# Rework of the first phase: context norm squares and sums spread around the first modulation tile, and the rope/lambda tables built in three parts

A Trainium2 kernel in Tile, reviewed for correctness before it was run.

## The reference

~~~python
import math
import jax, jax.numpy as jnp
from jax import lax
import numpy as np
D_MODEL = 2048
BATCH = 1
SEQ = 256
DEPTH = 1
CTX_LEN = 256
GRID_W = 64
ATTN_HEADS = 8
ATTN_HEAD_DIM = 64
ATTN_VALUE_DIM = 2 * ATTN_HEAD_DIM
ATTN_WIDTH = ATTN_HEADS * ATTN_VALUE_DIM
QK_WIDTH = 2 * ATTN_HEADS * ATTN_HEAD_DIM
ROPE_THETA = 10000.0
Q_BLOCK = 128
POOL_WINDOWS = (2, 4, 8, 16)
POOL_GROUPS = len(POOL_WINDOWS)
POOL_WIDTH = D_MODEL // 2
POOL_GROUP_DIM = POOL_WIDTH // POOL_GROUPS
N_BRANCHES = 2
D_FF = 4 * D_MODEL
EPS = 1e-6
Q_OFF = 0
K_OFF = Q_OFF + QK_WIDTH
V_OFF = K_OFF + QK_WIDTH
P_OFF = V_OFF + ATTN_WIDTH
G_OFF = P_OFF + POOL_WIDTH
IN_WIDTH = G_OFF + N_BRANCHES * D_MODEL
kernel_name = "hybrid_diffattn_pool_dit_layer"
def rmsnorm(x, w):
    xf = x.astype(jnp.float32)
    y = xf * lax.rsqrt(jnp.mean(xf * xf, axis=-1, keepdims=True) + EPS)
    return (y * w.astype(jnp.float32)).astype(x.dtype)
def modulate(x, w, shift, scale):
    return rmsnorm(x, w) * (1 + scale) + shift
def split_qk(t):
    B, L, _ = t.shape
    return t.reshape(B, L, 2 * ATTN_HEADS, ATTN_HEAD_DIM).transpose(0, 2, 1, 3)
def split_v(t):
    B, L, _ = t.shape
    return t.reshape(B, L, ATTN_HEADS, ATTN_VALUE_DIM).transpose(0, 2, 1, 3)
def axial_rope(x, row, col):
    half = x.shape[-1] // 2
    inv_freq = ROPE_THETA ** (-jnp.arange(0, half, 2, dtype=jnp.float32) / half)
    def rot(xa, pos):
        ang = pos.astype(jnp.float32)[:, None] * inv_freq[None, :]
        cos, sin = jnp.cos(ang), jnp.sin(ang)
        x1, x2 = xa[..., : half // 2], xa[..., half // 2:]
        return jnp.concatenate([x1 * cos - x2 * sin, x1 * sin + x2 * cos], axis=-1)
    xf = x.astype(jnp.float32)
    out = jnp.concatenate([rot(xf[..., :half], row), rot(xf[..., half:], col)], axis=-1)
    return out.astype(x.dtype)
def diff_attention(q, k, v, lam):
    B, _, Lq, dh = q.shape
    Lk = k.shape[2]
    nblk = Lq // Q_BLOCK
    qb = q.reshape(B, 2 * ATTN_HEADS, nblk, Q_BLOCK, dh).transpose(2, 0, 1, 3, 4)
    scale = dh ** -0.5
    def block(qi):
        s = jnp.einsum('bhqd,bhkd->bhqk', qi, k, preferred_element_type=jnp.float32) * scale
        p = jax.nn.softmax(s, axis=-1).reshape(B, ATTN_HEADS, 2, Q_BLOCK, Lk)
        a = (p[:, :, 0] - lam * p[:, :, 1]).astype(v.dtype)
        return jnp.einsum('bhqk,bhkd->bqhd', a, v)
    o = lax.map(block, qb)
    return o.transpose(1, 0, 2, 3, 4).reshape(B, Lq, ATTN_HEADS, ATTN_VALUE_DIM)
def multiscale_pool(u, pool_w, pool_scale):
    B, L, _ = u.shape
    uf = u.astype(jnp.float32)
    cs = jnp.pad(jnp.cumsum(uf, axis=1), ((0, 0), (1, 0), (0, 0)))
    t = jnp.arange(L)
    outs = []
    for g, w in enumerate(POOL_WINDOWS):
        sl = slice(g * POOL_GROUP_DIM, (g + 1) * POOL_GROUP_DIM)
        lo = jnp.clip(t - w // 2, 0, L)
        hi = jnp.clip(t + w - w // 2, 0, L)
        csg = cs[..., sl]
        mean = (csg[:, hi] - csg[:, lo]) / (hi - lo).astype(jnp.float32)[None, :, None]
        outs.append(mean - uf[..., sl])
    d = jnp.stack(outs, axis=2).astype(u.dtype)
    y = jnp.einsum('blgc,gcd->blgd', d, pool_w).reshape(B, L, POOL_WIDTH)
    return y * pool_scale
def token_mixer(q, k_all, v_all, pool_in, gate_logits, lam, lam_init, subln_w,
                pool_w, pool_scale, w_a_up, w_b_up, w_o):
    B, L = pool_in.shape[:2]
    heads = diff_attention(q, k_all, v_all, lam)
    heads = rmsnorm(heads, subln_w) * (1.0 - lam_init)
    y_a = heads.reshape(B, L, ATTN_WIDTH) @ w_a_up
    y_b = multiscale_pool(pool_in, pool_w, pool_scale) @ w_b_up
    g = jax.nn.sigmoid(gate_logits.astype(jnp.float32)).astype(y_a.dtype)
    g_a, g_b = g[..., :D_MODEL], g[..., D_MODEL:]
    return (g_a * y_a + g_b * y_b) @ w_o
def sq_relu_mlp(h, w1, w2):
    return jnp.square(jax.nn.relu(h @ w1)) @ w2
def setup_inputs(seed: int = 0) -> dict:
    key = jax.random.key(seed)
    ks = jax.random.split(key, 24)
    f32 = jnp.float32
    def nrm(k, shape, scale):
        return jax.random.normal(k, shape, f32) * scale
    return {
        "x": nrm(ks[0], (BATCH, SEQ, D_MODEL), 1.0),
        "c": nrm(ks[1], (BATCH, D_MODEL), 1.0),
        "ctx": nrm(ks[2], (BATCH, CTX_LEN, D_MODEL), 1.0),
        "c_ctx": nrm(ks[3], (D_MODEL,), 1.0),
        "w_mod": nrm(ks[4], (DEPTH, D_MODEL, 6 * D_MODEL), D_MODEL ** -0.5),
        "b_mod": nrm(ks[5], (DEPTH, 6 * D_MODEL), 0.02),
        "norm_attn_w": 1.0 + nrm(ks[6], (DEPTH, D_MODEL), 0.1),
        "w_in": nrm(ks[7], (DEPTH, D_MODEL, IN_WIDTH), D_MODEL ** -0.5),
        "q_norm_w": 1.0 + nrm(ks[8], (DEPTH, ATTN_HEAD_DIM), 0.1),
        "k_norm_w": 1.0 + nrm(ks[9], (DEPTH, ATTN_HEAD_DIM), 0.1),
        "lambda_q1": nrm(ks[10], (DEPTH, ATTN_HEAD_DIM), 0.1),
        "lambda_k1": nrm(ks[11], (DEPTH, ATTN_HEAD_DIM), 0.1),
        "lambda_q2": nrm(ks[12], (DEPTH, ATTN_HEAD_DIM), 0.1),
        "lambda_k2": nrm(ks[13], (DEPTH, ATTN_HEAD_DIM), 0.1),
        "subln_w": 1.0 + nrm(ks[14], (DEPTH, ATTN_VALUE_DIM), 0.1),
        "pool_w": nrm(ks[15], (DEPTH, POOL_GROUPS, POOL_GROUP_DIM, POOL_GROUP_DIM), POOL_GROUP_DIM ** -0.5),
        "pool_scale": 1.0 + nrm(ks[16], (DEPTH, POOL_WIDTH), 0.1),
        "w_a_up": nrm(ks[17], (DEPTH, ATTN_WIDTH, D_MODEL), ATTN_WIDTH ** -0.5),
        "w_b_up": nrm(ks[18], (DEPTH, POOL_WIDTH, D_MODEL), POOL_WIDTH ** -0.5),
        "w_o": nrm(ks[19], (DEPTH, D_MODEL, D_MODEL), D_MODEL ** -0.5),
        "norm_mlp_w": 1.0 + nrm(ks[20], (DEPTH, D_MODEL), 0.1),
        "w_ff1": nrm(ks[21], (DEPTH, D_MODEL, D_FF), D_MODEL ** -0.5),
        "w_ff2": nrm(ks[22], (DEPTH, D_FF, D_MODEL), D_FF ** -0.5),
    }
def reference(x, c, ctx, c_ctx, w_mod, b_mod, norm_attn_w, w_in, q_norm_w, k_norm_w,
              lambda_q1, lambda_k1, lambda_q2, lambda_k2, subln_w, pool_w, pool_scale,
              w_a_up, w_b_up, w_o, norm_mlp_w, w_ff1, w_ff2):
    L = x.shape[1]
    rows = L // GRID_W
    row = jnp.repeat(jnp.arange(rows), GRID_W)
    col = jnp.tile(jnp.arange(GRID_W), rows)
    x_ctx = ctx
    for l in range(DEPTH):
        last = l == DEPTH - 1
        lam_init = 0.8 - 0.6 * math.exp(-0.3 * l)
        lam = (jnp.exp(jnp.sum(lambda_q1[l].astype(jnp.float32) * lambda_k1[l].astype(jnp.float32)))
               - jnp.exp(jnp.sum(lambda_q2[l].astype(jnp.float32) * lambda_k2[l].astype(jnp.float32)))
               + lam_init)
        mod = (jax.nn.silu(c) @ w_mod[l] + b_mod[l])[:, None, :]
        sa, ca, ga, sm, cm, gm = jnp.split(mod, 6, axis=-1)
        mod_c = jax.nn.silu(c_ctx) @ w_mod[l] + b_mod[l]
        sa_c, ca_c, ga_c, sm_c, cm_c, gm_c = jnp.split(mod_c, 6, axis=-1)
        h_c = modulate(x_ctx, norm_attn_w[l], sa_c, ca_c)
        if last:
            p_c_kv = h_c @ w_in[l][:, K_OFF:P_OFF]
        else:
            p_c = h_c @ w_in[l]
            p_c_kv = p_c[..., K_OFF:P_OFF]
        k_c = rmsnorm(split_qk(p_c_kv[..., :QK_WIDTH]), k_norm_w[l])
        v_c = split_v(p_c_kv[..., QK_WIDTH:])
        h = modulate(x, norm_attn_w[l], sa, ca)
        p = h @ w_in[l]
        q = axial_rope(rmsnorm(split_qk(p[..., Q_OFF:K_OFF]), q_norm_w[l]), row, col)
        k = axial_rope(rmsnorm(split_qk(p[..., K_OFF:V_OFF]), k_norm_w[l]), row, col)
        v = split_v(p[..., V_OFF:P_OFF])
        k_all = jnp.concatenate([k, k_c], axis=2)
        v_all = jnp.concatenate([v, v_c], axis=2)
        mix = token_mixer(q, k_all, v_all, p[..., P_OFF:G_OFF], p[..., G_OFF:], lam, lam_init,
                          subln_w[l], pool_w[l], pool_scale[l], w_a_up[l], w_b_up[l], w_o[l])
        x = x + ga * mix
        x = x + gm * sq_relu_mlp(modulate(x, norm_mlp_w[l], sm, cm), w_ff1[l], w_ff2[l])
        if not last:
            q_c = rmsnorm(split_qk(p_c[..., Q_OFF:K_OFF]), q_norm_w[l])
            mix_c = token_mixer(q_c, k_c, v_c, p_c[..., P_OFF:G_OFF], p_c[..., G_OFF:], lam, lam_init,
                                subln_w[l], pool_w[l], pool_scale[l], w_a_up[l], w_b_up[l], w_o[l])
            x_ctx = x_ctx + ga_c * mix_c
            x_ctx = x_ctx + gm_c * sq_relu_mlp(modulate(x_ctx, norm_mlp_w[l], sm_c, cm_c),
                                               w_ff1[l], w_ff2[l])
    return x
_drawn_inputs = setup_inputs
def setup_inputs(seed=0):
    import zlib
    import numpy as np
    out = dict(_drawn_inputs(seed))
    spreads = {}
    factors = {'q_norm_w': 4.508,
     'k_norm_w': 3.719,
     'lambda_q1': 200.0,
     'lambda_q2': 158.096,
     'lambda_k2': 8.0}
    for name, (base, spread) in spreads.items():
        noise = np.random.default_rng([zlib.crc32(name.encode()), seed]).standard_normal(out[name].shape)
        drawn = base * np.exp(spread * noise) if base else spread * noise
        out[name] = __import__('jax').numpy.asarray(drawn.astype(out[name].dtype))
    for name, factor in factors.items():
        out[name] = (out[name] * factor).astype(out[name].dtype)
    return out
~~~

## The kernel before

This version passed the check below.

Parts that the change does not touch are left out, as marked.

~~~python
import math
from functools import partial
from contextlib import ExitStack
import numpy as np
import concourse.bass as bass
import concourse.tile as tile
from concourse import mybir
from concourse._compat import with_exitstack
F32 = mybir.dt.float32
F32R = mybir.dt.float32r
AF = mybir.ActivationFunctionType
ALU = mybir.AluOpType
AX = mybir.AxisListType
P = 128
D = 2048
KT = D // P
T = 256
NH = 8
EPS = 1e-6
LAM0 = 0.8 - 0.6 * math.exp(0.0)
SQ_MAX = 3.39e38
SUM_MAX = 3.385e38
EVERY = 4.4
WINDOWS = (2, 4, 8, 16)
PRM = {}
# ... lines 26 to 30 left out
PRM_W = _o
PRQ = {}
_o = 0
for _n, _w in (("cos", 128), ("sin", 128), ("wq", 64), ("wk", 64), ("lq1", 64), ("lk1", 64),
               ("lq2", 64), ("lk2", 64)):
    PRQ[_n] = (_o, _o + _w)
    _o += _w
PRQ_W = _o
@with_exitstack
def layer(ctx: ExitStack, tc, a, out):
    nc = tc.nc
    pool = ctx.enter_context(tc.tile_pool(name="sb", bufs=1))
    psum = ctx.enter_context(tc.tile_pool(name="ps", bufs=8, space=bass.MemoryType.PSUM))
    pe, gp = nc.tensor, nc.gpsimd
    pin = tc.keep_in_program_order
    ordered = [False]
    ordered_pe = [False]
    class Engine:
# ... lines 49 to 51 left out
        def __getattr__(self, name):
            emit = getattr(self.engine, name)
            return (lambda *a, **k: pin(emit(*a, **k))) if self.flag[0] else emit
    act, vec, pe, sp = Engine(nc.scalar, ordered), Engine(nc.vector, ordered), Engine(nc.tensor, ordered_pe), nc.sync
    def bank(name):
        return psum.tile([P, 512], F32, tag="ps", name=name)
    def work(name, shape=None, dt=F32):
        return pool.tile(shape or [P, 512], dt, tag="w2", name=name, bufs=9)
    def s16(name, shape, dt=F32):
        return pool.tile(shape, dt, tag="s16", name=name, bufs=7)
    def s8(name, shape, dt=F32):
        return pool.tile(shape, dt, tag="s8", name=name, bufs=2)
    def small(name, n):
        return pool.tile([P, 16], F32, tag="sm", name=name, bufs=12)[:, 0:n]
    def pairtile(name):
        return s16(name, [P, 2, 8, T], F32R)
    mods = {}
    late = [None]
    credit = [0.0]
    credit_rate = [0.0]
# ... lines 72 to 86 left out
    def raw_chunk(src, n=1024):
        raw = pool.tile([P, n], F32, tag="raw", name="raw", bufs=5)
        sp.dma_start(raw, src)
        return raw
    def chain(*gens):
# ... lines 92 to 96 left out
    for f in range(KT):
# ... lines 98 to 101 left out
        if f == 0:
            for i in range(4):
                plan("cT", i)
        if f % 2 == 0:
            plan("w_k", 0, f // 2)
            plan("w_q", 0, f // 2)
    FIRST_LOADS = len(stream)
# ... lines 109 to 137 left out
    AHEAD = 2
    FIRST_AHEAD = 6
# ... lines 140 to 147 left out
    done = [0]
    wide = [None]
    def mod_raw(f, i):
        home = f % 2 if f > 7 else f % 4
        if home == 0:
            return pool.tile([P, 1024], F32, tag="raw", name="raw", bufs=5)
# ... lines 154 to 157 left out
    def load_next():
        key, rate = stream[len(loaded)]
        src = a[key[0]]
        for i in key[1:]:
            src = src[i]
        if key[0] == "prq":
            nc.sync.dma_start(prq, src)
            loaded.append((key, None, None))
            return
        if key[0] in ("cT", "x"):
            dst = cT[:, 4 * key[1]:4 * key[1] + 4, :] if key[0] == "cT" else x1_tile()[:, key[1], key[2] * 512:key[2] * 512 + 512]
            nc.sync.dma_start(dst, src)
            loaded.append((key, None, None))
            return
        n = src.shape[-1]
        if key[0] == "w_m":
            raw = mod_raw(*key[1:])
            sp.dma_start(raw, src)
            loaded.append((key, raw, raw))
            return
        if key[0] in ("w_k", "w_q") and key[1] == 0:
            raw = pool.tile([P, n], F32, tag="aT", name="raw", bufs=2)
            sp.dma_start(raw, src)
            loaded.append((key, raw, raw))
            return
        raw = raw_chunk(src, n)
        if key == ("w_ff1a", 0):
            hi, lo = (pool.tile([P, n], F32R, tag="aT", name=nm, bufs=2) for nm in ("hi0", "lo0"))
# ... lines 186 to 199 left out
        else:
            hi = pool.tile([P, n], F32R, tag="whi", name="whi", bufs=3)
            lo = pool.tile([P, n], F32R, tag="wlo", name="wlo", bufs=3)
        act.copy(hi, raw)
        vec.tensor_sub(lo, raw, hi.bitcast(F32))
        loaded.append((key, hi, lo))
        credit[0] += rate if late[0] is not None else 0.0
        credit_rate[0] = rate
        while credit[0] >= 1.0:
            credit[0] -= 1.0
            if "gm" not in mods or mods["gm"] is not None or key[0] in ("w_ff1a", "w_ff1"):
                next(late[0], None)
    def wchunk(*key, ahead=AHEAD):
        while len(loaded) < min(done[0] + 1 + ahead, len(stream)) or loaded[done[0]][1] is None:
            if loaded and done[0] < len(loaded) and loaded[done[0]][1] is None:
                done[0] += 1
                continue
            load_next()
        got, hi, lo = loaded[done[0]]
        assert got == key, (got, key)
        loaded[done[0]] = None
        done[0] += 1
        tick()
        return hi, lo
    def first_chunk(*key):
        return wchunk(*key, ahead=min(FIRST_AHEAD, FIRST_LOADS - done[0] - 1))[0]
    def split(hi, lo, src):
        act.copy(hi, src)
        vec.tensor_sub(lo, src, hi.bitcast(F32))
    def mm3(o, l_hi, l_lo, r_hi, r_lo, start, stop):
        pe.matmul(o, l_hi, r_hi, start=start, stop=False)
        pe.matmul(o, l_hi, r_lo, start=False, stop=False)
        pe.matmul(o, l_lo, r_hi, start=False, stop=stop)
    def rsq(v, n, div, tag=None):
        mk = (lambda nm: small(nm, n)) if n <= 16 else (lambda nm: work(nm, [P, n]))
        y = mk(tag or "rq_y")
        pin(act.activation(y, v, AF.Ln, scale=div * 2.0 ** -64, bias=epsb))
        act.activation(y, y, AF.Exp, scale=-0.5, bias=ebias)
        t = mk("rq_t")
        vec.scalar_tensor_tensor(t, y, -0.5 * div, y, ALU.mult, ALU.mult)
        vec.scalar_tensor_tensor(t, v, EPS / div, t, ALU.add, ALU.mult)
        vec.scalar_tensor_tensor(y, t, 1.5, y, ALU.add, ALU.mult)
        return y
    prm = pool.tile([P, PRM_W], F32, tag="prm", name="prm")
    prq = pool.tile([P, PRQ_W], F32, tag="macc", name="prq", bufs=1)
    nc.sync.dma_start(prm, a["prm"])
    xT = s16("xT", [P, KT, T])
    cT = s16("cT", [P, KT, T])
    for i in range(4):
        nc.sync.dma_start(xT[:, 4 * i:4 * i + 4, :], a["xT"][i])
    def pr(name):
        lo, hi = PRM[name]
        return prm[:, lo:hi]
    def pq(name):
        lo, hi = PRQ[name]
        return prq[:, lo:hi]
    ident = pr("ident")
    ones = pool.tile([P, P], F32R, tag="ones", name="ones")
    vec.memset(ones.bitcast(F32), 1.0)
    ebias = pool.tile([P, 1], F32, tag="ebias", name="ebias")
    vec.memset(ebias, -32.0 * math.log(2.0))
    epsb = pool.tile([P, 1], F32, tag="epsb", name="epsb")
    vec.memset(epsb, EPS * 2.0 ** -64)
    mean = pool.tile([P, P], F32, tag="mean", name="mean")
    vec.memset(mean, 1.0 / P)
    sg = work("sg", [P, 32])
    act.activation(sg, prm[:, PRM["c"][0]:PRM["cc"][1]], AF.Sigmoid)
    tc.keep_in_program_order(act.preload_act_table_set("natural_log_exp_and_others"))
    sil = pool.tile([P, 2, KT], F32, tag="sil", name="sil")
    vec.tensor_mul(sil.rearrange("p a k -> p (a k)"), sg, prm[:, PRM["c"][0]:PRM["cc"][1]])
    cv = work("cv", [P, KT, 32])
    vec.memset(cv, 0.0)
    vec.tensor_copy(cv[:, :, 0:2], sil.rearrange("p a k -> p k a"))
    stack = pr("stack")
    vec.tensor_scalar(pr("bca"), pr("bca"), 1.0, None, ALU.add)
    bias2 = prm[:, PRM["bca"][0]:PRM["bsa"][1]].rearrange("p (a k) -> p a k", a=2)
    tabs = pool.tile([P, 4, 2, 64], F32, tag="tabs", name="tabs")
    wkt = pool.tile([P, 64], F32, tag="wkt", name="wkt")
    nlam = pool.tile([P, 1], F32, tag="nlam", name="nlam")
    sub8 = pool.tile([P, 1], F32, tag="sub8", name="sub8")
    vec.tensor_scalar(sub8, pr("subln"), 1.0 - LAM0, None, ALU.mult)
    def tables():
        vec.tensor_copy(wkt, pq("wk"))
        vec.tensor_scalar(pq("wq"), pq("wq"), 0.125, None, ALU.mult)
        for i, w in enumerate(("wq", "wk")):
            wv = pq(w)
            for t in range(2):
                vec.tensor_mul(tabs[:, 2 * i, t, :], pq("cos")[:, t * 64:t * 64 + 64], wv)
                so = tabs[:, 2 * i + 1, t, :].rearrange("p (a b f) -> p a b f", a=2, b=2)
                si = pq("sin")[:, t * 64:t * 64 + 64].rearrange("p (a b f) -> p a b f", a=2, b=2)
                wr = wv.rearrange("p (a b f) -> p a b f", a=2, b=2)
                for b in range(2):
                    vec.tensor_mul(so[:, :, b, :], si[:, :, b, :], wr[:, :, 1 - b, :])
        lm = work("lm", [P, 2, 64])
        lam2 = small("lam2", 2)
        for i in range(2):
            vec.tensor_mul(lm[:, i, :], pq(f"lq{i + 1}"), pq(f"lk{i + 1}"))
        vec.reduce_sum(lam2, lm, axis=AX.X)
        act.activation(lam2, lam2, AF.Exp)
        vec.tensor_sub(nlam, lam2[:, 1:2], lam2[:, 0:1])
        vec.tensor_scalar(nlam, nlam, -LAM0, None, ALU.add)
    hL = [pairtile("hL0")]
    hC = [pairtile("hC0")]
    def act_slice(tiles, k, part):
        return tiles[k // 8][:, part, k % 8, :]
    def both(tiles, k):
        return tiles[k // 8][:, :, k % 8, :]
    def tok(tiles, k, part, t):
        return tiles[k // 8][:, part, k % 8, t * P:t * P + P]
    def mod_tile(f, ps):
        raws = [first_chunk("w_m", f, i) for i in range(4)]
        c = (f % 2) * T
        for i in range(4):
            for j in range(4):
                k = 4 * i + j
                pe.matmul(ps[32 * j:32 * j + 32, c:c + T], cv[:, k, :], raws[i][:, j * T:j * T + T],
                          start=k < 4, stop=k >= 12)
        blocks = work("blocks", [P, T])
        vec.transpose(blocks, ps[:, c:c + T])
        return blocks.rearrange("p (a g r) -> p a g r", a=2, g=4)
    def mod_columns(f, blocks):
        pt = bank("modT")
        for g in range(4):
            pe.matmul(pt[32 * g:32 * g + 32, 0:4], stack, blocks[:, :, g, 0:2], start=True, stop=True)
        c3 = small("col", 4).rearrange("p (a c) -> p a c", a=2)
        vec.tensor_add(c3, pt[:, 0:4].rearrange("p (a c) -> p a c", a=2), bias2[:, :, f:f + 1].broadcast_to([P, 2, 2]))
        vec.tensor_scalar(c3[:, 0, :], c3[:, 0, :], pr("nw")[:, f:f + 1], None, ALU.mult)
        return c3
    def hidden(f, c3):
        us = []
        for t, src in enumerate((xT, cT)[:len(rms)]):
            u = work("hw", [P, T])
            vec.scalar_tensor_tensor(u, src[:, f, :], c3[:, 0, t:t + 1], rms[t], ALU.mult, ALU.mult)
            us.append(u)
        for t, u in enumerate(us):
            add_shift(f, t, u, c3)
    def hidden_context(f, c3):
        u = work("hw", [P, T])
        vec.scalar_tensor_tensor(u, cT[:, f, :], c3[:, 0, 1:2], rms[1], ALU.mult, ALU.mult)
        add_shift(f, 1, u, c3)
    def add_shift(f, t, u, c3):
# ... lines 341 to 346 left out
    def xmm(banks, toks, k, hi, lo, sl, first, last):
        for ps, (h, t) in zip(banks, toks):
            mm3(ps, tok(h, k, 0, t), tok(h, k, 1, t), hi[:, sl], lo[:, sl], first, last)
    def xstat(w, banks, toks, nk=8, last=1, more=0, held_back=None):
        for ch in range(nk - last + 1):
            n = last if ch == nk - last else 1
            chunks = [wchunk(*w, ch + i, ahead=max(AHEAD - i, more if i == last - 1 else 0)) for i in range(n)]
            order = [(i, kk, t) for i in range(n) for kk in range(2) for t in range(len(banks))]
            if ch == nk - last:
                order.sort(key=lambda o: o[2])
            groups = [order] if n == 1 else [[o for o in order if o[2] == t] for t in range(len(banks))]
            for group in groups:
                for part in range(2):
                    for i, kk, t in group:
                        k = 2 * (ch + i) + kk
                        h, tt = toks[t]
                        wt = chunks[i][part][:, kk * 512:kk * 512 + 512]
                        if part == 0:
                            pe.matmul(banks[t], tok(h, k, 0, tt), wt, start=k == 0, stop=False)
                            pe.matmul(banks[t], tok(h, k, 1, tt), wt, start=False, stop=False)
                        elif held_back is not None and group is groups[-1] and k >= 2 * nk - 3:
                            held_back.append(partial(pe.matmul, banks[t], tok(h, k, 0, tt), wt, start=False,
                                                     stop=k == 2 * nk - 1))
                        else:
                            pe.matmul(banks[t], tok(h, k, 0, tt), wt, start=False, stop=k == 2 * nk - 1)
            yield len(banks)
    turned = [0, 0]
    def qk_evac(ps, tt, g, dest, tab, wait):
        raw = work("qraw")
        act.copy(raw, ps)
        sq = work("qsq")
        act.activation(sq, ps, AF.Square)
        ss = small("qss", 8)
        vec.reduce_sum(ss, sq.rearrange("p (h d) -> p h d", d=64), axis=AX.X)
        r = rsq(ss, 8, 1.0 / 64)
        r3 = raw.rearrange("p (h d) -> p h d", d=64)
        vec.tensor_mul(r3, r3, r.unsqueeze(2).broadcast_to([P, 8, 64]))
        if tt < 2:
            sq3 = sq.rearrange("p (h d) -> p h d", d=64)
            for ax in range(2):
                for b in range(2):
                    o = ax * 32 + b * 16
                    i = ax * 32 + (1 - b) * 16
                    vec.tensor_mul(sq3[:, :, o:o + 16], r3[:, :, i:i + 16],
                                   tabs[:, tab + 1, tt, o:o + 16].unsqueeze(1).broadcast_to([P, 8, 16]))
            vec.tensor_mul(r3, r3, tabs[:, tab, tt, :].unsqueeze(1).broadcast_to([P, 8, 64]))
            gp.tensor_add(raw, raw, sq)
        else:
            vec.tensor_mul(r3, r3, wkt.unsqueeze(1).broadcast_to([P, 8, 64]))
        def turn():
            pt = bank("qkT")
            for i in range(4):
                pin(pe.transpose(pt[:, i * P:i * P + P], raw[:, i * P:i * P + P], ident))
            act.copy(dest[:, 4 * g:4 * g + 4, tt * P:tt * P + P], pt.rearrange("p (i t) -> p i t", t=P))
            turned[g] += 1
        later(wait, turn)
    def square_sums(src, eng, sb, i):
        sq = [work("sq") for _ in range(2)]
        for h in range(2):
            k = 4 * i + 2 * h
            xs = src[:, k:k + 2, :].rearrange("p a t -> p (a t)")
            act.activation(sq[h], xs, AF.Square)
        eng.tensor_add(sq[0], sq[0], sq[1])
        return lambda: [pin(pe.matmul(sb[:, 0:T], mean, sq[0][:, h * T:h * T + T], start=(i + h == 0), stop=(i + h == 4)))
                        for h in range(2)]
    fb = {}
    held = {}
    def product(n, k):
        w = "w_q" if n == "q" else "w_k"
        if w not in fb:
            fb[w] = [bank(f"{w}_{t}") for t in range(4 if n != "q" else 2)]
        hi, lo = held[w, k // 2]
        kk = k % 2
        for t in range(2):
            t4 = t + (2 if n == "kc" else 0)
            xmm([fb[w][t4]], [tokens(4)[t4]], k, hi, lo, slice(kk * 512, kk * 512 + 512), k == 0, k == KT - 1)
    cols = {}
    total = []
    def context_squares(i):
        sq = [work("sq") for _ in range(2)]
        for h in range(2):
            act.activation(sq[h], cT[:, 4 * i + 2 * h:4 * i + 2 * h + 2, :].rearrange("p a t -> p (a t)"), AF.Square)
        vec.tensor_add(sq[0], sq[0], sq[1])
        if total:
            vec.tensor_add(total[0], total[0], sq[0])
        else:
            total.append(sq[0])
    ordered_pe[0] = ordered[0] = True
    sb = bank("ssq")
    for i in range(4):
        square_sums(xT, vec, sb, i)()
    rms = [rsq(sb[:, 0:T], T, P / D, "rms")]
    blocks = {}
    def features(f):
        if f == 8:
            hL.append(pairtile("hL1"))
            hC.append(pairtile("hC1"))
        cols[f] = mod_columns(f, blocks[f])
        hidden(f, cols[f])
    def context_norm():
        sq = total[0]
        vec.tensor_add(sq[:, 0:T], sq[:, 0:T], sq[:, T:2 * T])
        sb = bank("ssq")
        pe.matmul(sb[:, 0:T], mean, sq[:, 0:T], start=True, stop=True)
        rms.append(rsq(sb[:, 0:T], T, P / D, "rms"))
    def keep(w, j, raw):
        if w == "w_k":
            if not first:
                first.append(s16("first", [P, 4, 1024], F32R))
            i = 2 * (j % 2)
            held[w, j] = first[0][:, i, :], first[0][:, i + 1, :]
        else:
            held[w, j] = [pool.tile([P, 1024], F32R, tag=tag, name=tag, bufs=3) for tag in ("whi", "wlo")]
        split(*held[w, j], raw)
    for f in range(KT):
        if f % 2 == 0:
            ps = bank("mod")
        blocks[f] = mod_tile(f, ps)
        if f == 0:
            features(0)
            for i in range(4):
                context_squares(i)
            context_norm()
        elif f == 1:
            product("kc", 0)
            features(1)
        else:
            for n in ("kx", "q", "kc") if f < KT - 1 else ("kx", "q"):
                product(n, f - 1)
        if f % 2 == 0:
            for w in ("w_k", "w_q"):
                keep(w, f // 2, first_chunk(w, 0, f // 2))
        if f == 0:
            hidden_context(0, cols[0])
            product("kx", 0)
            product("q", 0)
        if f > 1:
            features(f)
        if f == 11:
            tables()
    for n, k in (("kc", KT - 2), ("kx", KT - 1), ("q", KT - 1), ("kc", KT - 1)):
        product(n, k)
    ordered_pe[0] = ordered[0] = False
    kb, qb = fb["w_k"], fb["w_q"]
    qT = s8("qT", [P, NH, T])
    kT = s16("kT", [P, NH, 2 * T])
    for t in range(4):
        qk_evac(kb[t], t, 0, kT, 2, 3 + t)
    for t in range(2):
        qk_evac(qb[t], t, 0, qT, 0, 6 + t)
    ga_bc = s8("ga_bc", [P, D])
    parts = []
    def late_gen():
        for name in ("ga", "cm", "sm", "gm"):
            if name == "ga":
                dst = ga_bc
            elif name == "gm":
                mods["gm"] = None
                yield
                mods["gm"] = s8("gm_bc", [P, D])
                dst = mods["gm"]
            else:
                if "sb" not in mods:
                    mods["sb"] = s16("sb", [P, 2, D])
                dst = mods["sb"][:, 0 if name == "cm" else 1, :]
            for half in range(2):
                yield
                for part in parts:
                    if part in waiting:
                        waiting.remove(part)
                        part[1]()
                acc = pool.tile([P, 1024], F32, tag="macc", name="macc", bufs=1)
                gp.memset(acc, 0.0)
                nc.gpsimd.dma_start(acc[0:1, :], a["b_" + name][half])
                norm_w = []
                for k in range(KT):
                    raw = raw_chunk(a["w_" + name][half, k])
                    if name == "cm" and k == 8:
                        for q in range(2):
                            norm_w.append(work("nmw"))
                            nc.gpsimd.dma_start(norm_w[q], a["nmw"][2 * half + q])
                    later(2 if credit_rate[0] < 1 else 1, partial(late_part, acc, raw, k))
                    parts.append(waiting[-1])
                    if k == KT - 1:
                        o = dst[:, half * 1024:half * 1024 + 1024]
# ... lines 532 to 534 left out
    def late_part(acc, raw, k):
        pin(vec.scalar_tensor_tensor(acc, raw, sil[:, 0, k:k + 1], acc, ALU.mult, ALU.add))
    def late_split(acc, norm_w, o):
        for q in range(2):
            part = partial(late_half, q, acc, norm_w, o)
            if q == 0:
                part()
            else:
                later(2, part)
                parts.append(waiting[-1])
    def late_half(q, acc, norm_w, o):
        ah, al = work("ah", dt=F32R), work("al", dt=F32R)
        split(ah, al, acc[:, q * 512:q * 512 + 512])
        later(3, partial(late_sum, ah, al, norm_w[q] if norm_w else None, o[:, q * 512:q * 512 + 512]))
    def late_sum(ah, al, wr, o):
        ps = bank("late")
        pin(pe.matmul(ps, ones, ah, start=True, stop=False))
        pe.matmul(ps, ones, al, start=False, stop=True)
        if wr is not None:
            vec.scalar_tensor_tensor(o, ps, 1.0, wr, ALU.add, ALU.mult)
        else:
            act.copy(o, ps)
# ... lines 557 to 559 left out
    def v_group(g):
        bs = [bank(f"v{g}_{t}") for t in range(4)]
        for ch, w in enumerate(xstat(("w_v", g), bs, tokens(4))):
            yield w if g == 0 or ch > 1 else 2 * ch
        for t in range(4):
            act.copy(v[:, t, g * 512:g * 512 + 512], bs[t])
        values[0] += 4
    def k_group(g):
        bs = [bank(f"k{g}_{t}") for t in range(4)]
        for ch, w in enumerate(xstat(("w_k", g), bs, tokens(4))):
            if ch < 7:
                yield w
# ... lines 572 to 574 left out
    def q_group(g):
        bs = [bank(f"q{g}_{t}") for t in range(2)]
        for _ in xstat(("w_q", g), bs, tokens(2)):
            yield 0
# ... lines 579 to 584 left out
    def scores(h, qt):
        pp, mx, sm = [], small("mx", 2), small("sm2", 2)
        bs = []
        for p in range(2):
            ps = bank("sc")
            sl = slice(64 * p, 64 * p + 64)
            pe.matmul(ps, qT[sl, h, qt * P:qt * P + P], kT[sl, h, :], start=True, stop=True)
            vec.reduce_max(mx[:, p:p + 1], ps, axis=AX.X, negate=True)
            bs.append(ps)
        for p in range(2):
# ... lines 595 to 600 left out
        act.activation(pp[1], pp[1], AF.Copy, scale=r[:, 1:2])
        vec.scalar_tensor_tensor(pp[0], pp[0], r[:, 0:1], pp[1], ALU.mult, ALU.add)
        return pp[0]
    def a_transpose(h, qt, at):
        if qt == 0:
            aTs[h] = pool.tile([P, 4, T], F32, tag="aT", name="aT", bufs=2)
        pt = bank("aTp")
        for i in range(4):
            pin(pe.transpose(pt[:, i * P:i * P + P], at[:, i * P:i * P + P], ident))
        act.copy(aTs[h][:, :, qt * P:qt * P + P], pt.rearrange("p (i t) -> p i t", t=P))
    def av(h):
        assert h < values[0]
        if h % 2 == 0:
            ob[h // 2] = bank("ob")
        ps = ob[h // 2]
        for kc in range(4):
            pe.matmul(ps[:, (h % 2) * T:(h % 2) * T + T], v[:, kc, h * P:h * P + P], aTs[h][:, kc, :],
                      start=(kc == 0), stop=(kc == 3))
        if h % 2 == 1:
            osb = work("osb")
            act.copy(osb, ps)
            sq = work("osq")
            act.activation(sq, ps, AF.Square)
            gp.tensor_scalar(sq, sq, SQ_MAX, None, ALU.min)
            def norm():
                sp = bank("osum")
                pin(pe.matmul(sp, mean, sq, start=True, stop=True))
                r = rsq(sp, 512, 1.0)
                vec.scalar_tensor_tensor(r, sp, SUM_MAX / P, r, ALU.is_lt, ALU.mult)
                vec.scalar_tensor_tensor(osb, osb, sub8, r, ALU.mult, ALU.mult)
                o2 = osb.rearrange("p (a t) -> p a t", t=T)
                split(oT[:, 0, h - 1:h + 1, :], oT[:, 1, h - 1:h + 1, :], o2)
                heads[0] += 2
            later(5, norm)
    def attention(h0, h1):
        units = [(h, qt) for h in range(h0, h1) for qt in range(2)]
        behind = []
        for u in units + [None, None]:
            while u and turned[u[0] // 4] < 6 or len(behind) == 2 and behind[0][1] == 1 and values[0] < behind[0][0]:
                yield
# ... lines 641 to 649 left out
        yield
    ybh = [None]
    diff = []
    def pooling():
        yb = pairtile("yb")
        ybh[0] = yb
        diff.clear()
        for g, w in enumerate(WINDOWS):
            ps = bank("pin")
            for i in range(2):
                for kc in range(2):
# ... lines 661 to 671 left out
            for i in range(2):
                src = work("za", [P, T + 16])
                gp.memset(src[:, 0:8], 0.0)
                gp.memset(src[:, T + 8:T + 16], 0.0)
                act.copy(src[:, 8:T + 8], ps[:, i * T:i * T + T])
                step, n = 1, T + 16
                while step < w:
                    n -= step
                    gp.tensor_add(src[:, 0:n], src[:, 0:n], src[:, step:step + n])
                    step *= 2
                sums.append(src[:, s0:s0 + T])
            later(3 if g < 3 else 6, partial(pool_diff, g, w, ps, sums))
    def pool_diff(g, w, ps, sums):
        d = work("d")
        n0, n1 = w // 2, w // 2 - 1
        e0 = PRM["edge"][0] + sum(x - 1 for x in WINDOWS[:g]) * 2
        for i, s in enumerate(sums):
            pin(vec.tensor_mul(s[:, 0:n0], s[:, 0:n0], prm[:, e0:e0 + n0]))
            if n1:
                vec.tensor_mul(s[:, T - n1:T], s[:, T - n1:T], prm[:, e0 + n0:e0 + n0 + n1])
            sl = slice(i * T, i * T + T)
            vec.scalar_tensor_tensor(d[:, sl], s, 1.0 / w, ps[:, sl], ALU.mult, ALU.subtract)
        diff.append((work("dh", dt=F32R), work("dl", dt=F32R)))
        later(1, partial(split, *diff[-1], d))
    def pool_out(g):
        dh, dl = diff[g]
        wh, wl = wchunk("pool_w", g)
        pd = bank("pd")
        for i in range(2):
            for k in range(2):
# ... lines 702 to 709 left out
    def gates():
        for g in range(4):
            if g % 2 == 0:
                mix.append(pairtile(f"mix{g // 2}"))
            part = []
            for gname, wname in (("w_gb_in", "w_b"), ("w_ga_in", "w_a")):
                pg = [bank(f"pg{t}") for t in range(2)]
                for ch, w in enumerate(xstat((gname, g), pg, tokens(2))):
                    if g == 0 and gname == "w_gb_in" and ch == 1:
                        pool_out(2)
# ... lines 720 to 725 left out
                if wname == "w_a":
                    assert heads[0] == NH
                src = [oT] if wname == "w_a" else [ybh[0]]
                py = [bank(f"pyy{t}") for t in range(2)]
                yield from xstat((wname, g), py, [(src, 0), (src, 1)], nk=4)
                for t in range(2):
                    vec.tensor_mul(sgm[t], sgm[t], py[t])
                part.append(sgm)
            for t in range(2):
                vec.tensor_add(part[0][t], part[0][t], part[1][t])
            later(4, partial(mix_turn, g, part[0]))
    def mix_turn(g, part):
        turn4(mix[g // 2], 4 * (g % 2), part)
    def turn4(m, k8, part):
        for i in range(2):
            pt = bank("turnT")
            for t in range(2):
                for kk in range(2):
                    f = (2 * i + kk) * P
                    pin(pe.transpose(pt[:, kk * T + t * P:kk * T + t * P + P], part[t][:, f:f + P], ident))
            k = k8 + 2 * i
            split(m[:, 0, k:k + 2, :], m[:, 1, k:k + 2, :], pt.rearrange("p (a t) -> p a t", t=T))
    def run(bulk, side, every):
        n = -every
        for w in bulk:
            n += w
            while n >= every:
                n -= every
                next(side, None)
    run(v_group(0), iter(()), 1)
    run(chain(q_group(1), k_group(1), v_group(1), pooling(), gates()), attention(0, 8), EVERY)
    tc.keep_in_program_order(act.preload_act_table_set("natural_log_exp_and_others"))
    x1 = x1_tile()
    ssq = small("ssq8", 8)
    yt = s16("yt", [P, 2, D])
    def scaled(g):
        gs = slice(g * 512, g * 512 + 512)
        for t in range(2):
            vec.tensor_mul(yt[:, t, gs], x1[:, t, gs], mods["sb"][:, 0, gs])
    def projected(g, t, ps):
        gs = slice(g * 512, g * 512 + 512)
        tmp = work("xtmp")
        vec.tensor_mul(tmp, ps, ga_bc[:, gs])
        vec.tensor_add(x1[:, t, gs], tmp, x1[:, t, gs])
        sq = work("x1sq")
        act.activation(sq, x1[:, t, gs], AF.Square, accum_out=ssq[:, 4 * t + g:4 * t + g + 1])
    r2 = {}
    def norm2(t):
        rv = small("rv", 1)
        vec.reduce_sum(rv, ssq[:, 4 * t:4 * t + 4], axis=AX.X)
        r2[t] = rsq(rv, 1, 1.0 / D)
    held_back = []
    for g in range(4):
        bs = [bank(f"wo{t}") for t in range(2)]
        for ch, _ in enumerate(xstat(("w_o", g), bs, [(mix, 0), (mix, 1)], last=4 if g == 3 else 1, more=4 if g == 3 else 0,
                                     held_back=held_back if g == 3 else None)):
            ordered_pe[0] = g == 3 and ch == 3
        if g < 3:
# ... lines 784 to 790 left out
    def shifted(kp, ts=(0, 1)):
        fs = slice(kp * T, kp * T + T)
        for t in ts:
            pin(nc.vector.scalar_tensor_tensor(yt[:, t, fs], yt[:, t, fs], r2[t], mods["sb"][:, 1, fs], ALU.mult, ALU.add))
    def hidden2(kp, ts=(0, 1)):
        turned2(kp, ts)()
    def turned2(kp, ts):
        if kp // 4 == len(h2):
            h2.append(pairtile("h2_1"))
        pt = bank("h2T")
        for t in ts:
            for kk in range(2):
                pe.transpose(pt[:, kk * T + t * P:kk * T + t * P + P],
                             yt[:, t, kp * T + kk * P:kp * T + kk * P + P], ident)
        k8 = (2 * kp) % 8
        ht = h2[kp // 4]
        sl = slice(ts[0] * P, ts[-1] * P + P)
        src = pt.rearrange("p (a t) -> p a t", t=T)[:, :, sl]
        hi = ht[:, 0, k8:k8 + 2, sl]
        act.copy(hi, src)
        return lambda: vec.tensor_sub(ht[:, 1, k8:k8 + 2, sl], src, hi.bitcast(F32))
    acc = s16("acc", [P, 2, D])
    acts = {}
    def ff1_first(wo):
        ordered[0] = True
        bs = [[bank(f"f1_{t}{h}") for h in range(2)] for t in range(2)]
        chunks = {}
        def products(k, t, hs=(0, 1)):
# ... lines 819 to 863 left out
        for h in range(2):
            part = []
            for t in range(2):
                r = work("relu")
                act.activation(r, bs[t][h], AF.Relu)
                gp.tensor_mul(r, r, r)
                part.append(r)
            later(3 + h, partial(turn4, at, 4 * h, part))
    def ff1(b):
        at = pairtile("act")
        acts[b] = at
        for i in range(4):
            s = work("f1s")
            for j in range(2):
                f = 8 * b - 8 + 2 * i + j
                ps = bank("f1")
                for kc in range(2):
                    hi, lo = wchunk("w_ff1", f, kc)
                    for kk in range(8):
                        k = 8 * kc + kk
                        pe.matmul(ps, hi[:, kk * P:kk * P + P], both(h2, k), start=k == 0, stop=False)
                    for kk in range(8):
                        k = 8 * kc + kk
                        pe.matmul(ps[:, T:2 * T], lo[:, kk * P:kk * P + P], act_slice(h2, k, 0), start=False,
                                  stop=k == KT - 1)
                c = work("f1c", [P, T])
                act.copy(c, ps[:, T:2 * T])
                vec.tensor_add(s[:, j * T:j * T + T], ps[:, 0:T], c)
            sq = work("rsq2")
            r = work("relu")
            act.activation(r, s, AF.Relu)
            gp.tensor_mul(sq, r, r)
            split(at[:, 0, 2 * i:2 * i + 2, :], at[:, 1, 2 * i:2 * i + 2, :], sq.rearrange("p (a t) -> p a t", t=T))
    def ff2(b):
        at = [acts[b]]
        for g in range(4):
            bs = [bank(f"f2_{t}") for t in range(2)]
            for _ in xstat(("w_ff2", b, g), bs, [(at, 0), (at, 1)], nk=4, last=2 if b == 7 and g == 3 else 1):
                pass
# ... lines 903 to 938 left out
def _layout(inp):
    f = {k: np.asarray(v) for k, v in inp.items()}
    m = {}
    def put(name, arr):
        m[name] = np.ascontiguousarray(arr)
    for n, s in (("xT", "x"), ("cT", "ctx")):
        put(n, f[s][0].T.reshape(4, 4, P, T).transpose(0, 2, 1, 3))
    put("x", f["x"][0].reshape(2, P, 4, 512).transpose(0, 2, 1, 3))
    wm, bm = f["w_mod"][0], f["b_mod"][0]
    chunk = {n: slice(i * D, (i + 1) * D) for i, n in enumerate(("sa", "ca", "ga", "sm", "cm", "gm"))}
    both = np.stack([wm[:, chunk[n]].reshape(4, 4, P, KT, 128) for n in ("ca", "sa")], 4)
    put("w_m", both.transpose(3, 0, 2, 1, 4, 5).reshape(KT, 4, P, 1024))
# ... lines 951 to 977 left out
    pc = {"ident": np.eye(P, dtype=np.float32), "c": _cols(f["c"][0]), "cc": _cols(f["c_ctx"]),
          "bsa": _cols(bm[chunk["sa"]]), "bca": _cols(bm[chunk["ca"]]), "nw": _cols(f["norm_attn_w"][0]),
          "pscale": _cols(f["pool_scale"][0]), "subln": f["subln_w"][0][:, None],
          "edge": np.broadcast_to(edge, (P, len(edge))), "stack": np.tile(np.eye(32, dtype=np.float32), (4, 1))}
# ... lines 982 to 1001 left out
def kernel(**inputs):
# ... lines 1003 to 1006 left out
    aps = {n: nc.dram_tensor(f"in_{n}_dram", v.shape, mybir.dt.from_np(v.dtype), kind="ExternalInput").ap()
           for n, v in arrays.items()}
    out = nc.dram_tensor("out_0_dram", (T, D), F32, kind="ExternalOutput").ap()
# ... lines 1010 to 1014 left out
~~~

## The change

The change smooths the Scalar and Vector load at the start of the layer. The context RMS norm now shares the `squares`/`square_sums` helpers with the token norm. Half of its squares are issued before the first modulation tile, and all its sums accumulate in PSUM through the `mean` matmul. Its `rsq` comes after the first weight splits, and the table setup is divided over tiles 9, 11 and 13 instead of one burst at tile 11.

~~~diff
--- before.py
+++ after.py
@@ -277,20 +277,22 @@
     wkt = pool.tile([P, 64], F32, tag="wkt", name="wkt")
     nlam = pool.tile([P, 1], F32, tag="nlam", name="nlam")
     sub8 = pool.tile([P, 1], F32, tag="sub8", name="sub8")
     vec.tensor_scalar(sub8, pr("subln"), 1.0 - LAM0, None, ALU.mult)
-    def tables():
-        vec.tensor_copy(wkt, pq("wk"))
-        vec.tensor_scalar(pq("wq"), pq("wq"), 0.125, None, ALU.mult)
-        for i, w in enumerate(("wq", "wk")):
-            wv = pq(w)
+    def tables(part):
+        if part == 0:
+            vec.tensor_copy(wkt, pq("wk"))
+            vec.tensor_scalar(pq("wq"), pq("wq"), 0.125, None, ALU.mult)
+        if part < 2:
+            wv = pq(("wq", "wk")[part])
             for t in range(2):
-                vec.tensor_mul(tabs[:, 2 * i, t, :], pq("cos")[:, t * 64:t * 64 + 64], wv)
-                so = tabs[:, 2 * i + 1, t, :].rearrange("p (a b f) -> p a b f", a=2, b=2)
+                vec.tensor_mul(tabs[:, 2 * part, t, :], pq("cos")[:, t * 64:t * 64 + 64], wv)
+                so = tabs[:, 2 * part + 1, t, :].rearrange("p (a b f) -> p a b f", a=2, b=2)
                 si = pq("sin")[:, t * 64:t * 64 + 64].rearrange("p (a b f) -> p a b f", a=2, b=2)
                 wr = wv.rearrange("p (a b f) -> p a b f", a=2, b=2)
                 for b in range(2):
                     vec.tensor_mul(so[:, :, b, :], si[:, :, b, :], wr[:, :, 1 - b, :])
+            return
         lm = work("lm", [P, 2, 64])
         lam2 = small("lam2", 2)
         for i in range(2):
             vec.tensor_mul(lm[:, i, :], pq(f"lq{i + 1}"), pq(f"lk{i + 1}"))
@@ -399,17 +401,18 @@
                 pin(pe.transpose(pt[:, i * P:i * P + P], raw[:, i * P:i * P + P], ident))
             act.copy(dest[:, 4 * g:4 * g + 4, tt * P:tt * P + P], pt.rearrange("p (i t) -> p i t", t=P))
             turned[g] += 1
         later(wait, turn)
-    def square_sums(src, eng, sb, i):
+    def squares(src, i):
         sq = [work("sq") for _ in range(2)]
         for h in range(2):
             k = 4 * i + 2 * h
-            xs = src[:, k:k + 2, :].rearrange("p a t -> p (a t)")
-            act.activation(sq[h], xs, AF.Square)
-        eng.tensor_add(sq[0], sq[0], sq[1])
-        return lambda: [pin(pe.matmul(sb[:, 0:T], mean, sq[0][:, h * T:h * T + T], start=(i + h == 0), stop=(i + h == 4)))
-                        for h in range(2)]
+            act.activation(sq[h], src[:, k:k + 2, :].rearrange("p a t -> p (a t)"), AF.Square)
+        return sq
+    def square_sums(sq, sb, i):
+        vec.tensor_add(sq[0], sq[0], sq[1])
+        for h in range(2):
+            pe.matmul(sb[:, 0:T], mean, sq[0][:, h * T:h * T + T], start=(i + h == 0), stop=(i + h == 4))
     fb = {}
     held = {}
     def product(n, k):
         w = "w_q" if n == "q" else "w_k"
@@ -420,36 +423,21 @@
         for t in range(2):
             t4 = t + (2 if n == "kc" else 0)
             xmm([fb[w][t4]], [tokens(4)[t4]], k, hi, lo, slice(kk * 512, kk * 512 + 512), k == 0, k == KT - 1)
     cols = {}
-    total = []
-    def context_squares(i):
-        sq = [work("sq") for _ in range(2)]
-        for h in range(2):
-            act.activation(sq[h], cT[:, 4 * i + 2 * h:4 * i + 2 * h + 2, :].rearrange("p a t -> p (a t)"), AF.Square)
-        vec.tensor_add(sq[0], sq[0], sq[1])
-        if total:
-            vec.tensor_add(total[0], total[0], sq[0])
-        else:
-            total.append(sq[0])
     ordered_pe[0] = ordered[0] = True
     sb = bank("ssq")
     for i in range(4):
-        square_sums(xT, vec, sb, i)()
+        square_sums(squares(xT, i), sb, i)
     rms = [rsq(sb[:, 0:T], T, P / D, "rms")]
+    context = [squares(cT, i) for i in range(2)]
     blocks = {}
     def features(f):
         if f == 8:
             hL.append(pairtile("hL1"))
             hC.append(pairtile("hC1"))
         cols[f] = mod_columns(f, blocks[f])
         hidden(f, cols[f])
-    def context_norm():
-        sq = total[0]
-        vec.tensor_add(sq[:, 0:T], sq[:, 0:T], sq[:, T:2 * T])
-        sb = bank("ssq")
-        pe.matmul(sb[:, 0:T], mean, sq[:, 0:T], start=True, stop=True)
-        rms.append(rsq(sb[:, 0:T], T, P / D, "rms"))
     def keep(w, j, raw):
         if w == "w_k":
             if not first:
                 first.append(s16("first", [P, 4, 1024], F32R))
@@ -463,11 +451,12 @@
             ps = bank("mod")
         blocks[f] = mod_tile(f, ps)
         if f == 0:
             features(0)
+            context += [squares(cT, i) for i in range(2, 4)]
+            sb = bank("ssq")
             for i in range(4):
-                context_squares(i)
-            context_norm()
+                square_sums(context[i], sb, i)
         elif f == 1:
             product("kc", 0)
             features(1)
         else:
@@ -476,15 +465,16 @@
         if f % 2 == 0:
             for w in ("w_k", "w_q"):
                 keep(w, f // 2, first_chunk(w, 0, f // 2))
         if f == 0:
+            rms.append(rsq(sb[:, 0:T], T, P / D, "rms"))
             hidden_context(0, cols[0])
             product("kx", 0)
             product("q", 0)
         if f > 1:
             features(f)
-        if f == 11:
-            tables()
+        if f in (9, 11, 13):
+            tables(f // 2 - 4)
     for n, k in (("kc", KT - 2), ("kx", KT - 1), ("q", KT - 1), ("kc", KT - 1)):
         product(n, k)
     ordered_pe[0] = ordered[0] = False
     kb, qb = fb["w_k"], fb["w_q"]
~~~

## The check

The check is the build for the chip, then a run in the instruction-level simulator with its race detector on. The run must end, and the outputs must be finite and agree with the reference within bounds. The ways it can end:

A. it passes
B. a data race: two accesses to the same memory (SBUF, PSUM or DRAM) that nothing orders, a PSUM bank conflict among them
C. a semaphore race: a wait that different increments can meet, or an increment or clear that is not ordered with a wait and can change what the wait sees
D. deadlock or hang: instructions wait on each other for ever, whether the build finds the cycle, the simulator stops, or the run times out
E. NaN or inf turns up in an output or on the way
F. wrong values: finite, but they differ from the reference by more than the check allows
G. a read of memory that was never written or still holds another tile's data, or an access out of bounds
H. the build refuses the kernel: no space, an operand or instruction that the hardware rules do not allow, or a check of the builder such as low-precision accumulation
I. the chip stops the program with an error

## The review, before the run

**Inputs of the moved squares (least trusted).** `context = [squares(cT, i) for i in range(2)]` now runs before `for f in range(KT)`. It emits four Square activations that read `cT[:, 0:8, :]`.

The setup code loads only `prm` and `xT` directly. `cT` gets its data from the stream: `plan("cT", i)` queues the four slabs, and `load_next` issues `nc.sync.dma_start(dst, src)` when it reaches those keys. `load_next` is called only from `wchunk`, and the first `wchunk` call visible is `first_chunk("w_m", 0, 0)` inside `mod_tile(0, ps)`. That comes after the new line.

Counting the old order: at `done = 0` with `ahead = 6`, `wchunk` issues stream entries 0 to 6. If the left-out plan lines put the four `w_m` chunks first, these are those four plus `cT` slabs 0 to 2. The next call issues slab 3. The old `context_squares` ran after `mod_tile(0)`, so all four slabs were already written in program order.

In the new order `len(loaded)` is 0 when slabs 0 and 1 are read. Tile derives dependencies from the accesses traced so far, so these activations have no writer to wait for. The later DMAs are merely ordered behind the reads as write-after-read.

`cT` is a fresh tile, so the reads meet unwritten bytes. If they were let through, the NaN would enter the token sum, `rms[1]`, every context key and value, and then the output. No marked omission between the allocation of `cT` and this line looks able to hold a load; the only one is the short block at `add_shift`. Slabs 2 and 3 are squared after `mod_tile(0)` and are safe.

**Work slots (`w2`, 9).** After `features(0)` the long-lived tiles are `cv`, `rms[0]` and four context squares, which makes 6. Four more squares make 10. The tenth waits for `context[0][1]`, which the Vector add in `square_sums(context[0], …)` frees. That add sits behind only `features(0)` work on Vector and needs none of the later squares. Per-engine pinning therefore leaves no cycle; only a pin that orders all engines together would. `blocks` and `hw` peak at 8 before that point.

**PSUM banks (8).** The context `ssq` bank now lives until the `rsq` after `keep`. Mod, ssq, two kx and two q make 6, and two kc make 8. `modT` for tile 1 comes after the `rsq` Vector read that frees ssq and after the transpose that reads the mod bank last, so it needs no ninth. Safe.

**Accumulation.** `start=(i + h == 0)` holds only for (0,0) and `stop=(i + h == 4)` only for (3,1). The group has its bank to itself, so no other group's start can clear its bits, which the Trainium skill's PSUM page says are cleared by bank and quadrant. Both halves of `sq[0]` are summed, so the mean matches the old `context_norm`.

**`rms` length.** `features(0)` still sees one entry, so `hidden` handles only `xT`. `rms.append` precedes `hidden_context(0, …)`. Reassigning `sb` is harmless because the earlier `rsq` is already traced.

**Tables.** `f // 2 - 4` gives 0, 1, 2 for 9, 11, 13. Part 0 scales `wq` before using it, part 1 uses `wk`, and part 2 reaches `lm`, `lam2` and `nlam`. All finish before `qk_evac`.

Part 0 now reads `prq` two tiles earlier. The loads then reach six entries past `w_m(9,3)`, so a `prq` planned by tile 10 is covered. Its plan line is among the left-out ones, a lesser doubt.

**Removed pins.** `ordered_pe[0]` is already True around both uses of `square_sums`, so those matmuls stay pinned.

The reported form could be an uninitialised read, a builder refusal, a scheduling failure over a tile with no slot, or NaN.

A 6%, B 1%, C 1%, D 12%, E 14%, F 2%, G 53%, H 10%, I 1%

Forecast: G

## The result

The version read memory that it had not written, or went out of bounds.

~~~text
RuntimeError: Attempt to read data for sbuf tensor cT_65 (id: 9) accessed memory that's uninitialized
~~~

## The repair

A later version passed the same check. Against the failing version:

~~~diff
--- before.py
+++ after.py
@@ -423,19 +423,18 @@
         for t in range(2):
             t4 = t + (2 if n == "kc" else 0)
             xmm([fb[w][t4]], [tokens(4)[t4]], k, hi, lo, slice(kk * 512, kk * 512 + 512), k == 0, k == KT - 1)
     cols = {}
     ordered_pe[0] = ordered[0] = True
     sb = bank("ssq")
     for i in range(4):
         square_sums(squares(xT, i), sb, i)
     rms = [rsq(sb[:, 0:T], T, P / D, "rms")]
-    context = [squares(cT, i) for i in range(2)]
     blocks = {}
     def features(f):
         if f == 8:
             hL.append(pairtile("hL1"))
             hC.append(pairtile("hC1"))
         cols[f] = mod_columns(f, blocks[f])
         hidden(f, cols[f])
     def keep(w, j, raw):
         if w == "w_k":
@@ -445,18 +444,19 @@
             held[w, j] = first[0][:, i, :], first[0][:, i + 1, :]
         else:
             held[w, j] = [pool.tile([P, 1024], F32R, tag=tag, name=tag, bufs=3) for tag in ("whi", "wlo")]
         split(*held[w, j], raw)
     for f in range(KT):
         if f % 2 == 0:
             ps = bank("mod")
         blocks[f] = mod_tile(f, ps)
         if f == 0:
+            context = [squares(cT, i) for i in range(2)]
             features(0)
             context += [squares(cT, i) for i in range(2, 4)]
             sb = bank("ssq")
             for i in range(4):
                 square_sums(context[i], sb, i)
         elif f == 1:
             product("kc", 0)
             features(1)
         else:
~~~

## Which parts matter

Each of these was run through the same check:

- only the part of the repair at lines 454 to 454 (from `features(0)`) of the failing version: read memory that it had not written, or went out of bounds, as before

## Why

**The fault.** The changed code squares half of the context tile before anything has been issued to fill it:

`context = [squares(cT, i) for i in range(2)]`

The line stands before `for f in range(KT):`. Each call to `squares` emits two `act.activation(sq[h], src[:, k:k + 2, :]..., AF.Square)`. For i = 0 and 1 they read `cT[:, 0:8, :]`, slabs 0 and 1.

The setup code loads `prm` with `nc.sync.dma_start(prm, a["prm"])` and `xT` with four `dma_start` calls. For `cT` it only allocates: `cT = s16("cT", [P, KT, T])`. The data of `cT` come from the planned stream, where `plan("cT", i)` only queues a key. The transfer is emitted in `load_next`, at `nc.sync.dma_start(dst, src)`, and `load_next` is called from `wchunk`. In the printed code the first `wchunk` call is `first_chunk("w_m", f, i)` in `mod_tile(0, ps)`, which follows the new line.

So the Square activations are traced when `cT` has no writer. Dependencies come from the accesses traced so far, so the reads get no wait on a transfer, and the later transfers are write-after-read against them. The simulator finds the bytes unwritten and reports `Attempt to read data for sbuf tensor cT_65 (id: 9) accessed memory that's uninitialized`. The message names the tensor, not the instruction.

**Why the version before passed.** `context_squares(i)` ran after `blocks[f] = mod_tile(f, ps)` for f = 0. By then four `first_chunk` calls had been made. If the left-out plan lines put the four `w_m` chunks first, the stream holds those as entries 0 to 3 and the slabs as 4 to 7. The first call, with done = 0 and ahead = 6, issues entries 0 to 6. The second, with done = 1, issues entry 7. All four slabs then have a writer ahead of their readers.

**The repair.** It has two edits:

- Deleting the early line removes the reads that have no writer. This is the curative edit.
- Inserting `context = [squares(cT, i) for i in range(2)]` after `mod_tile(0, ps)` and before `features(0)` puts the same squares where the loads are already traced. It also defines `context` for the later `context += [...]`.

The run of parts decides between them. With only the insertion the early line still executes, and the run failed as before. Deletion alone was not run; by the code, `context += ...` would then meet a local variable that was never assigned. Both edits are therefore needed, the second as the new home for the work.

This is a cure, not a silencing: the activations now come after the transfers in traced order and gain a true read-after-write dependency. Slabs 0 and 1 are still squared before `features(0)`, so part of the early placement is kept.

The other parts of the change stand unaltered in the version that passed: `tables(part)` at tiles 9, 11 and 13, accumulation of the context sums in PSUM, and the later `rms.append(rsq(...))`. They have nothing to do with the failure.

**Not settled.** The evidence does not say which of the four activations tripped first. The exact order of stream entries is in left-out lines.

## On a chip

It would do harm: nothing orders the loads before these reads, and the architecture overview in the Trainium skill says that the engines are independent and synchronise only through semaphores. ScalarE would square whatever bytes stood in those SBUF columns, making `rms[1]` and so the context keys and values wrong, most likely without an error. This rests on the code and that page; no chip run is shown.

## The review in hindsight

The review named the fault and the letter. The deciding step was to ask who writes `cT` rather than where the new line sits among the engines: "The setup code loads only `prm` and `xT` directly", followed by the observation that `load_next` is reached only through `wchunk`, first called inside `mod_tile(0, ps)`. The count of stream entries then showed, under the assumed plan order, why the old position after `mod_tile(0)` was safe.

It also went on to what Tile does with such a read: no writer to wait for, and the later DMAs ordered behind it as write-after-read. That explains why the scheduler does not repair the order.

Its other checks agree with the run of the repaired version: work slots, PSUM banks, the accumulation flags, the length of `rms` and the split tables all pass there, though with the first four context squares after `mod_tile(0)`, so the failing order itself was not run past the bad read. The "lesser doubt" about `prq` being read two tiles earlier is closed by that run too, since the repair leaves `tables` untouched. No real flaw in the argument shows.

## What to carry to other kernels

When a read is moved earlier in a kernel whose loads are emitted lazily from a planned stream, find the call that actually emits the transfer; queuing a key or allocating a tile writes nothing. Tile's automatic waits cover only writers already traced, so a read placed before its load gets no wait on that load. When a repair moves a line, check that the old copy is gone: here, adding the later line while keeping the early one failed as before.
